# A change to a kernel

A Trainium2 kernel in raw Bass. Each change is traced through the code before it is run; then its result is given, and at the end why.

## The inputs

From the reference program:

~~~python
D_MODEL = 2048
BATCH = 1
SEQ = 256
DEPTH = 1
CHUNK = 64
D_MIX = D_MODEL
D_MLSTM = D_MIX // 2
MLSTM_HEADS = 4
MLSTM_HEAD_DIM = D_MLSTM // MLSTM_HEADS
D_LRU = D_MIX - D_MLSTM
LRU_BLOCKS = 8
LRU_BLOCK_DIM = D_LRU // LRU_BLOCKS
LRU_CONV = 4
LRU_C = 8.0
D_FF = 5632
FFN_CONV = 3
EPS = 1e-6
PROJ_COLS = 4 * D_MLSTM + 2 * MLSTM_HEADS + 2 * D_LRU
kernel_name = "hymba_mlstm_rglru_convffn"
_drawn_inputs = setup_inputs
def setup_inputs(seed: int = 0) -> dict:
    key = jax.random.key(seed)
    ks = jax.random.split(key, 24)
    f32 = jnp.float32
    def nrm(k, shape, scale):
        return jax.random.normal(k, shape, f32) * scale
    x = jax.random.normal(ks[0], (BATCH, SEQ, D_MODEL), f32)
    norm_mix_g = 1.0 + nrm(ks[1], (DEPTH, D_MODEL), 0.02)
    w_in = nrm(ks[2], (DEPTH, D_MODEL, PROJ_COLS), D_MODEL ** -0.5)
    i_bias = nrm(ks[3], (DEPTH, MLSTM_HEADS), 0.1)
    f_bias = jnp.linspace(3.0, 6.0, MLSTM_HEADS, dtype=f32)[None, :] + nrm(ks[4], (DEPTH, MLSTM_HEADS), 0.1)
    b_gate_m = jnp.concatenate([i_bias, f_bias], axis=-1)
    mlstm_norm_g = 1.0 + nrm(ks[5], (DEPTH, MLSTM_HEADS, MLSTM_HEAD_DIM), 0.02)
    lru_conv_w = nrm(ks[6], (DEPTH, LRU_CONV, D_LRU), LRU_CONV ** -0.5)
    lru_conv_b = nrm(ks[7], (DEPTH, D_LRU), 0.01)
    lru_wa = nrm(ks[8], (DEPTH, LRU_BLOCKS, LRU_BLOCK_DIM, LRU_BLOCK_DIM), LRU_BLOCK_DIM ** -0.5)
    lru_ba = nrm(ks[9], (DEPTH, D_LRU), 0.01)
    lru_wx = nrm(ks[10], (DEPTH, LRU_BLOCKS, LRU_BLOCK_DIM, LRU_BLOCK_DIM), LRU_BLOCK_DIM ** -0.5)
    lru_bx = nrm(ks[11], (DEPTH, D_LRU), 0.01)
    u = jax.random.uniform(ks[12], (DEPTH, D_LRU), f32, 0.9, 0.999)
    a_base = u ** (1.0 / LRU_C)
    lru_lambda = jnp.log(a_base) - jnp.log1p(-a_base)
    w_out = nrm(ks[13], (DEPTH, D_MIX, D_MODEL), D_MIX ** -0.5)
    norm_ffn_g = 1.0 + nrm(ks[14], (DEPTH, D_MODEL), 0.02)
    w_up = nrm(ks[15], (DEPTH, D_MODEL, 2 * D_FF), D_MODEL ** -0.5)
    ffn_conv_w = nrm(ks[16], (DEPTH, FFN_CONV, D_FF), FFN_CONV ** -0.5)
    ffn_conv_b = nrm(ks[17], (DEPTH, D_FF), 0.01)
    w_down = nrm(ks[18], (DEPTH, D_FF, D_MODEL), D_FF ** -0.5)
    norm_final_g = 1.0 + nrm(ks[19], (D_MODEL,), 0.02)
    return {"x": x, "norm_mix_g": norm_mix_g, "w_in": w_in, "b_gate_m": b_gate_m,
            "mlstm_norm_g": mlstm_norm_g, "lru_conv_w": lru_conv_w, "lru_conv_b": lru_conv_b,
            "lru_wa": lru_wa, "lru_ba": lru_ba, "lru_wx": lru_wx, "lru_bx": lru_bx,
            "lru_lambda": lru_lambda, "w_out": w_out, "norm_ffn_g": norm_ffn_g, "w_up": w_up,
            "ffn_conv_w": ffn_conv_w, "ffn_conv_b": ffn_conv_b, "w_down": w_down,
            "norm_final_g": norm_final_g}
def setup_inputs(seed=0):
    import zlib
    import numpy as np
    out = dict(_drawn_inputs(seed))
    spreads = {}
    factors = {'norm_mix_g': 3.001,
     'mlstm_norm_g': 18.877,
     'lru_conv_b': 3.18,
     'lru_ba': 39.115,
     'lru_bx': 29.799,
     'norm_ffn_g': 3.978,
     'ffn_conv_b': 24.074,
     'norm_final_g': 8.469}
    for name, (base, spread) in spreads.items():
        noise = np.random.default_rng([zlib.crc32(name.encode()), seed]).standard_normal(out[name].shape)
        drawn = base * np.exp(spread * noise) if base else spread * noise
        out[name] = __import__('jax').numpy.asarray(drawn.astype(out[name].dtype))
    for name, factor in factors.items():
        out[name] = (out[name] * factor).astype(out[name].dtype)
    return out
~~~

## The kernel

This version passes the check below. Parts that the changes do not touch are left out, as marked.

~~~python
from contextlib import ExitStack
import concourse.bass as bass
from concourse import mybir
F32 = mybir.dt.float32
F32R = mybir.dt.float32r
ALU = mybir.AluOpType
ACT = mybir.ActivationFunctionType
P = 128
D = 2048
S = 256
KT = D // P
ROWS = S // P
H = 4
# ... lines 14 to 18 left out
D_FF = 5632
FT = D_FF // P
# ... lines 21 to 23 left out
RING = 4
CH = 4
COLS = 256
HALF = CH * COLS
BANK = 512
MIX_GROUPS = 6
OUT_BODIES = KT // RING
UP_ITERS = D_FF // COLS
DOWN_BODIES = FT // RING
G_MIX = 0
G_OUT = G_MIX + H * MIX_GROUPS
G_UP = G_OUT + 2 * OUT_BODIES
G_DOWN = G_UP + 2 * UP_ITERS
G_END = G_DOWN + 2 * DOWN_BODIES
NOT_BANKED = 2 * OUT_BODIES
# ... lines 39 to 46 left out
PAR_GATE = PAR_FFN + FT * FFN_PAR
NPAR = PAR_GATE + 1
F_ROW = 32
# ... lines 50 to 55 stand in the diff
    def __init__(self, sem, base, names):
        self.sem, self.base, self.names = sem, base, names.split()
        self.n = len(self.names)
    def after(self, name, i=0):
# ... lines 60 to 66 stand in the diff
        def sb(name, shape, dt=F32, where=ctx):
            return where.enter_context(nc.sbuf_tensor(name, shape, dt))
        xres = sb("xres", [P, ROWS, D])
        xn = sb("xn", [P, ROWS, D])
# ... lines 71 to 73 left out
        aT = sb("aT", [P, RING, 2, S], F32R)
        par = sb("par", [P, NPAR])
        cst = sb("cst", [P, NCONST])
# ... lines 77 to 83 stand in the diff
        gate_cols = ExitStack()
        gwh = sb("gwh", [P, KT, P], F32R, where=gate_cols)
        gwl = sb("gwl", [P, KT, P], F32R, where=gate_cols)
        gate_cols.close()
        mixer = ExitStack()
        mixT = sb("mixT", [P, KT, S], where=mixer)
# ... lines 90 to 97 stand in the diff
        den = sb("den", [P, S], where=mixer)
        hT = sb("hT", [P, 2, S], where=mixer)
        hsq = sb("hsq", [P, 2, S], where=mixer)
# ... lines 101 to 114 left out
        hg = sb("hg", [P, 2 * H], where=mixer)
        gates = ExitStack()
        grow = sb("grow", [64, S], where=gates)
        gtmp = sb("gtmp", [64, S], where=gates)
        logf = sb("logf", [H, S], where=gates)
        fsum = sb("fsum", [H, S], where=gates)
        gdif = sb("gdif", [H, S], where=gates)
        neg = sb("neg", [H, 2, S], where=gates)
# ... lines 123 to 125 left out
        act = sb("act", [P, FT, S], where=ffn)
        fg = sb("fg", [P, 2, S + FTAPS - 1], where=ffn)
        fc = sb("fc", [P, 2, S], where=ffn)
        fs = sb("fs", [P, 2, S], where=ffn)
        fu = sb("fu", [P, 2, S], where=ffn)
        ffn.close()
        ps = ctx.enter_context(nc.psum_tensor("ps", [P, 8, BANK], F32))
        B_SC, B_R, B_PV, B_DEN = 4, 5, 6, 7
        B_I = B_SC
        x_landed = [sem(f"x_landed{n}") for n in range(2 * ROWS)]
        par_landed = sem("par_landed")
# ... lines 137 to 142 stand in the diff
        unit_used = sem("unit_used")
        group_free = sem("group_free")
        half_copied = sem("half_copied")
        a_hi_ready = sem("a_hi_ready")
        a_lo_ready = sem("a_lo_ready")
        stored = sem("stored")
# ... lines 149 to 175 stand in the diff
        def after(eng, steps, name, i=0):
            eng.wait_ge(steps.sem, steps.after(name, i))
        def did(ins, steps, name, seen={}):
            key = id(steps)
            assert steps.names[seen.get(key, 0) % steps.n] == name, (name, steps.names[seen.get(key, 0) % steps.n])
            seen[key] = seen.get(key, 0) + 1
            ins.then_inc(steps.sem, 1)
        block = ctx.enter_context(nc.Block())
        @block.sync
        def _(sp):
            xv = x.rearrange("a (r p) (c d) -> (a r) c p d", p=P, c=2)
            for c in range(2):
                for r in range(ROWS):
                    sp.dma_start(xres[:, r, c * HALF:(c + 1) * HALF], xv[r, c]).then_inc(x_landed[c * ROWS + r], 16)
            def load(group, s, src, dst):
                sp.wait_ge(lo_ready, group * RING + s + 1)
                sp.dma_start(dst, src).then_inc(raw_landed[s], 16)
# ... lines 193 to 198 left out
            def load_body(group, weights, b, half):
                rows = weights.rearrange("(b s p) n -> s p b n", s=RING, p=P)
# ... lines 201 to 206 left out
            def load_head(i, last):
                g0 = i * MIX_GROUPS + 2
                for g, col in enumerate((COL_V, COL_O, COL_XR, COL_GR)):
                    load_group(g0 + g, in_v, i * COLS + col)
                    if g == 1:
                        sp.wait_ge(pe_step, E1.after("lru", i - 1))
                        for n, view in enumerate((wa_v, wx_v)):
                            sp.dma_start(lru_w[:, :, n, :], view[bass.ds(i, 1)].rearrange("i k b j -> k (i b) j")).then_inc(lru_w_landed, 16)
# ... lines 215 to 225 left out
            with sp.Fori(0, UP_ITERS) as j:
                for g in range(2):
                    load_group(j * 2 + (G_UP + g), up_v, j * COLS + g * D_FF)
# ... lines 229 to 240 stand in the diff
            def act_fn(out_, in_, fn=ACT.Copy, **kw):
                return sc.activation(out_, in_, fn, **kw)
            def round_units(group, slots=range(RING)):
                for s in slots:
                    act_e.wait_ge(raw_landed[s], group * 16 + 16)
                    act_e.wait_ge(unit_used, group * RING + s + 1)
                    act_fn(w[:, s, :, 0, :], raw[:, s, :].rearrange("p (c n) -> p c n", c=CH)).then_inc(hi_ready, 1)
            def round_tiles(src, first, slots=range(RING)):
                for s in slots:
                    act_fn(aT[:, s, 0, :], src[:, bass.ds(first + s, 1), :].rearrange("p a n -> p (a n)")).then_inc(a_hi_ready, 1)
            def copy_half(group, pair, dst):
                act_e.wait_ge(unit_used, group * RING + 2 * RING)
                act_fn(dst, ps[:, 2 * pair:2 * pair + 2, 0:COLS]).then_inc(half_copied, 1)
            def squares(A, half, landed):
                for r in range(ROWS):
                    landed(r)
                    cols = slice(half * HALF, (half + 1) * HALF)
                    n = SSQ + half * ROWS + r
                    did(act_fn(xn[:, r, cols], xres[:, r, cols], ACT.Square, accum_out=small[:, n:n + 1]), A, f"sq{half}_{r}")
            def warm_sqrt(A):
                did(act_fn(small[:, WARM:WARM + 1], small[:, C_EPS:C_EPS + 1], ACT.Sqrt), A, "warm")
# ... lines 262 to 267 stand in the diff
                    kt = 2 * b + n
                    ins = act_fn(xT[:, kt, 0, :], ps[:, 4 + b % 4, n * S:(n + 1) * S],
                                 scale=par[:, gains + kt:gains + kt + 1])
                did(ins, A, f"t{b}")
            after(act_e, V0, "start")
# ... lines 273 to 280 stand in the diff
                round_units(0, [s])
            act_e.wait_ge(gate_landed, 16)
            did(act_fn(gwh[:], gw), A0, "gw_hi")
# ... lines 284 to 290 left out
            did(act_fn(grow[:], ps[0:64, B_SC, 0:S]), A0, "gate_half")
            after(act_e, V0, "f_abs")
            did(act_fn(gtmp[F_ROW:F_ROW + H], gtmp[F_ROW:F_ROW + H], ACT.Exp), A0, "f_exp")
# ... lines 294 to 308 stand in the diff
                after(act_e, E1, "pv", i)
                did(act_fn(hsq[:].rearrange("p a t -> p (a t)"), ps[:, B_PV, :], ACT.Square), A1, "hsq")
                round_units(g0 + 3)
                copy_half(g0 + 2, 0, xr[:, :, TAPS - 1:])
                after(act_e, V1, "hvar", i)
                did(act_fn(rstd_h[:], rstd_h[:], ACT.Sqrt, bias=small[:, C_TINY:C_TINY + 1]), A1, "rms_std")
# ... lines 315 to 320 stand in the diff
                               bias=lp[:, 0, bass.ds(i * 2 + n, 1)]), A1, f"r_tanh{n}")
                for n in range(2):
                    did(act_fn(ig[:, n, :], ps[:, B_I, n * S:(n + 1) * S], ACT.Tanh, scale=0.5,
                               bias=lp[:, 1, bass.ds(i * 2 + n, 1)]), A1, f"i_tanh{n}")
                after(act_e, A1, "r_tanh1", i)
                for n in range(2):
                    did(act_fn(lruA[:, n, :], rg[:, n, :], ACT.Exp, scale=lp[:, 2, bass.ds(i * 2 + n, 1)],
                               bias=lp[:, 2, bass.ds(i * 2 + n, 1)]), A1, f"lru_a{n}")
                for n in range(2):
# ... lines 330 to 337 stand in the diff
                if not last:
                    round_units(g0 + 5)
                after(act_e, V1, "gq", i)
# ... lines 341 to 348 left out
            def contraction(src, first_group, bodies, A, V):
                for half in range(2):
                    base = first_group + half * bodies + 1
                    if half == 1:
                        for s in range(RING):
                            round_units(base, [s])
                            round_tiles(src, RING, [s])
                        warm_sqrt(A)
                        squares(A, 0, lambda r: after(act_e, V, f"out0_{r}"))
                    with act_e.Fori(half, bodies - 1) as b:
                        for s in range(RING):
                            round_units(b + base, [s])
                            round_tiles(src, b * RING + RING, [s])
                    for s in range(RING):
                        if base + bodies - 1 < G_END:
                            round_units(base + bodies - 1, [s])
                        if half == 0:
                            round_tiles(src, 0, [s])
# ... lines 367 to 373 stand in the diff
                copy_half(group, 0, fg[:, :, FTAPS - 1:])
                after(act_e, V3, "c1_2", j)
                did(act_fn(fs[:], fc[:], ACT.Silu), A3, "silu")
            round_units(G_UP + 1)
            gate_post(G_UP, 0)
            with act_e.Fori(0, UP_ITERS - 1) as j:
                round_units(j * 2 + (G_UP + 2))
                act_e.wait_ge(dve_step, V3.after("act", j - 1))
# ... lines 382 to 389 left out
            contraction(act, G_DOWN, DOWN_BODIES, A4, V4)
            squares(A4, 1, lambda r: after(act_e, V4, f"out1_{r}"))
            std(A4, V4)
# ... lines 393 to 399 stand in the diff
            def split_units(group, slots=range(RING)):
                for s in slots:
                    dve.wait_ge(hi_ready, group * RING + s + 1)
                    v.tensor_tensor(w[:, s, :, 1, :], raw[:, s, :].rearrange("p (c n) -> p c n", c=CH),
                                    w[:, s, :, 0, :], ALU.subtract).then_inc(lo_ready, 1)
            def split_tiles(src, first, count, slots=range(RING)):
                for s in slots:
                    dve.wait_ge(a_hi_ready, count + s + 1)
                    v.tensor_tensor(aT[:, s, 1, :], src[:, bass.ds(first + s, 1), :].rearrange("p a n -> p (a n)"),
                                    aT[:, s, 0, :], ALU.subtract).then_inc(a_lo_ready, 1)
            def add_half(n, pair, dst):
                dve.wait_ge(half_copied, n + 1)
                v.tensor_tensor(dst, ps[:, 2 * pair:2 * pair + 2, COLS:2 * COLS], dst, ALU.add).then_inc(group_free, 1)
            def norm_scale(A, V):
# ... lines 414 to 418 left out
                after(dve, A, "std")
                did(v.reciprocal(small[:, RSTD:RSTD + ROWS], small[:, STD:STD + ROWS]), V, "rstd")
                after(dve, V, "rstd")
# ... lines 422 to 431 stand in the diff
                    kt = 2 * b + n
                    ins = v.scalar_tensor_tensor(out=xT[:, kt, 1, :], in0=ps[:, 4 + b % 4, n * S:(n + 1) * S],
                                                 scalar=par[:, gains + kt:gains + kt + 1], in1=xT[:, kt, 0, :],
                                                 op0=ALU.mult, op1=ALU.subtract)
                did(ins, V, f"t{b}")
            v.memset(small[:], 0.0).then_inc(lo_ready, RING)
            dve.wait_ge(lo_ready, RING)
            v.memset(small[:, C_EPS + 1:C_EPS + 2], 0.0).then_inc(group_free, FREE_AT_START)
            v.memset(ones[:], 1.0)
# ... lines 441 to 447 stand in the diff
                split_units(0, [s])
            after(dve, A0, "gw_hi")
            did(v.tensor_tensor(gwl[:], gw, gwh[:], ALU.subtract), V0, "gw_lo")
# ... lines 451 to 462 left out
            did(v.tensor_scalar(lp[:, 0:2, :], lru_par[:, 5:7, :], 0.5, None, ALU.mult), V0, "half_bias")
            after(dve, V0, "half_bias")
            did(v.tensor_scalar(lp[:, 3, :], lp[:, 3, :], LRU_C / 2, None, ALU.mult), V0, "nc_col")
            did(v.tensor_scalar(hg[:], par[:, PAR_HEAD:PAR_HEAD + 2 * H], 0.5, None, ALU.mult), V0, "hg")
# ... lines 467 to 470 left out
            did(v.tensor_tensor(grow[:], ps[0:64, B_SC, S:2 * S], grow[:], ALU.add), V0, "gate_sum")
            after(dve, V0, "gate_sum")
            did(v.tensor_scalar(grow[:], grow[:], par[0:64, PAR_GATE:PAR_GATE + 1], None, ALU.add), V0, "gate_bias")
            after(dve, V0, "gate_bias")
            did(v.tensor_scalar(gtmp[frow], grow[frow], -1.0, None, ALU.mult), V0, "f_neg")
            after(dve, V0, "f_neg")
            did(v.tensor_tensor(gtmp[frow], gtmp[frow], grow[frow], ALU.min), V0, "f_abs")
# ... lines 478 to 482 left out
            did(v.tensor_tensor_scan(fsum[:], one_row, logf[:], 0.0, ALU.mult, ALU.add), V0, "fsum")
            after(dve, V0, "fsum")
            did(v.tensor_tensor(gdif[:], grow[0:H], fsum[:], ALU.subtract), V0, "gdif")
            after(dve, V0, "gdif")
            did(v.tensor_tensor_scan(logf[:], one_row, gdif[:], 0.0, ALU.mult, ALU.max), V0, "cmax")
            after(dve, V0, "cmax")
            did(v.tensor_scalar(neg[:, 0, :], logf[:], -1.0, None, ALU.mult), V0, "neg_M")
            after(dve, V0, "neg_M")
            did(v.tensor_tensor(neg[:, 1, :], neg[:, 0, :], fsum[:], ALU.subtract), V0, "neg_m")
            after(dve, V0, "neg_m")
            did(v.tensor_scalar(neg[:, 1, :], neg[:, 1, :], FLOOR_LN, None, ALU.min), V0, "neg_clip")
            split_units(2)
            add_half(1, 1, kT[:])
# ... lines 496 to 504 stand in the diff
                g0 = i * MIX_GROUPS + 2
                def lpar(n, k):
# ... lines 507 to 517 stand in the diff
                did(v.scalar_tensor_tensor(out=pT[:], in0=ps[:, B_SC, 0:3 * P], scalar=DH ** -0.5, in1=decay[:],
                                           op0=ALU.mult, op1=ALU.mult), V1, "pT")
                split_units(g0 + 2)
# ... lines 521 to 527 stand in the diff
                chain("den")
                did(v.scalar_tensor_tensor(out=den[:], in0=den[:], scalar=EPS, in1=den[:], op0=ALU.mult, op1=ALU.mult), V1, "dsq")
                split_units(g0 + 3)
# ... lines 531 to 551 left out
                chain("og")
                for n in range(2):
                    did(v.scalar_tensor_tensor(out=mixT[:, bass.ds(i * 2 + n, 1), :].rearrange("p a t -> p (a t)"),
# ... lines 555 to 560 stand in the diff
                did(v.tensor_tensor(lruH[:], lruA[:], lruA[:], ALU.mult), V1, "asq")
                after(dve, A1, "lru_t1", i)
# ... lines 563 to 570 stand in the diff
                for n in range(2):
                    did(v.tensor_tensor_scan(lruH[:, n, :], lruA[:, n, :], lruU[:, n, :], 0.0, ALU.mult, ALU.add),
                        V1, f"scan{n}")
# ... lines 574 to 585 left out
                did(v.scalar_tensor_tensor(out=mixT[:, bass.ds(i * 2 + 2 * H, 2), :], in0=gr2[:], scalar=0.5, in1=lruH[:],
                                           op0=ALU.mult, op1=ALU.mult), V1, "mixl")
                if not last:
# ... lines 589 to 604 stand in the diff
                    if half == 1:
# ... lines 606 to 613 stand in the diff
                            split_tiles(src, b * RING + RING, b * RING + tiles, [s])
                    for s in range(RING):
                        if base + bodies - 1 < G_END:
# ... lines 617 to 625 stand in the diff
            did(v.memset(fg[:, :, 0:FTAPS - 1], 0.0), V2, "fpad")
            after(dve, V2, "fpad")
            def gate_post(n, j):
# ... lines 629 to 647 left out
            n_up = G_UP - NOT_BANKED
            split_units(G_UP + 1)
            gate_post(n_up, 0)
            with dve.Fori(0, UP_ITERS - 1) as j:
# ... lines 652 to 654 left out
                gate_post(j * 2 + (n_up + 2), j + 1)
            for s in range(RING):
# ... lines 657 to 683 stand in the diff
                did(nc.gpsimd.tensor_tensor(xn[:, r, 0:HALF], xres[:, r, 0:HALF], gfin[:, 0:HALF], ALU.mult), L4, f"xg{r}")
# ... lines 685 to 693 stand in the diff
                    for r in range(ROWS):
                        kt = 2 * b + n
                        ins = nc.tensor.transpose(ps[:, 4 + b % 4, n * S + r * P:n * S + (r + 1) * P],
                                                  xn[:, r, kt * P:(kt + 1) * P], ident)
                        if V is V0 and b == 0 and n == 0 and r == 0:
                            ins.then_inc(unit_used, RING)
                did(ins, E, f"t{b}")
            def unit(g, s, pair, rows_out=False):
                pe.wait_ge(lo_ready, g * RING + (s + 1 + RING))
                for c in range(CH):
                    kt = s * CH + c
                    for n in range(2):
                        full, rest = ps[:, 2 * pair + n, :], ps[:, 2 * pair + n, COLS:2 * COLS]
                        cut = slice(n * P, (n + 1) * P)
                        if rows_out:
                            mm(full, xT[:, kt, 0, cut], w[:, s, c, :, :].rearrange("p a n -> p (a n)"),
                               start=kt == 0, stop=False)
                            ins = mm(rest, xT[:, kt, 1, cut], w[:, s, c, 0, :], start=False, stop=kt == KT - 1)
                        else:
                            mm(full, w[:, s, c, 0, cut], xT[:, kt, :, :].rearrange("p a n -> p (a n)"),
                               start=kt == 0, stop=False)
                            ins = mm(rest, w[:, s, c, 1, cut], xT[:, kt, 0, :], start=False, stop=kt == KT - 1)
                ins.then_inc(unit_used, 1)
            def group(g, n_banked, pair, rows_out=False):
# ... lines 718 to 747 stand in the diff
                pe.wait_ge(group_free, freed(g0 - 1))
                after(pe, V1, "arg1", i)
                pe.wait_ge(act_step, A1.after("i_tanh1", i - 1))
                for n in range(2):
                    mm(ps[:, B_SC, 0:S], kT[:, n, 0:P], qT[:, n, :], start=n == 0, stop=n == 1)
                for n in range(2):
                    ins = mm(ps[:, B_SC, S:S + P], kT[:, n, P:S], qT[:, n, P:S], start=n == 0, stop=n == 1)
# ... lines 755 to 758 left out
                for n in range(2):
                    cut = slice(n * P, (n + 1) * P)
                    mm(ps[:, B_PV, n * S:(n + 1) * S], vN[:, 0, cut], pT[:, 0:S], start=True, stop=False)
                    mm(ps[:, B_PV, n * S + P:(n + 1) * S], vN[:, 1, cut], pT[:, S:S + P], start=False, stop=True)
# ... lines 763 to 773 stand in the diff
                    if s == 2:
                        after(pe, V1, f"conv1_{TAPS - 1}", i)
                        pe.wait_ge(lru_w_landed, i * 32 + 32)
                        for bank, k in ((B_R, 0), (B_I, 1)):
                            for n in range(2):
                                ins = mm(ps[:, bank, n * S:(n + 1) * S], lru_w[:, n, k, :], xc[:, n, :], start=True, stop=True)
                        did(ins, E1, "lru")
                if not last:
                    group(g0 + 4, g0 + 4, 0)
                    group(g0 + 5, g0 + 5, 1)
# ... lines 784 to 790 stand in the diff
                        pe.wait_ge(group_free, banked_before + FREE_AT_START)
                    def body(b, first=False, last=False):
                        for s in range(RING):
                            n_unit = b * RING + s
                            pe.wait_ge(lo_ready, n_unit + ((first + half * bodies) * RING + 1 + RING))
                            pe.wait_ge(a_lo_ready, n_unit + (count + half * bodies * RING + 1))
                            for r in range(ROWS):
                                cut = slice(r * P, (r + 1) * P)
                                for a_part, w_part in ((0, 0), (0, 1), (1, 0)):
                                    for n in range(2):
                                        ins = mm(ps[:, bank0 + 2 * r + n, :], aT[:, s, a_part, cut],
# ... lines 802 to 821 stand in the diff
    import concourse.bacc as bacc
    from concourse.bass_utils import run_bass_kernel_spmd
    a = {k: np.asarray(v) for k, v in inputs.items()}
    def cols(v, n):
# ... lines 826 to 832 left out
    par = np.concatenate([cols(a["norm_mix_g"][0], KT), cols(a["norm_ffn_g"][0], KT),
                          cols(a["mlstm_norm_g"][0].reshape(-1), 2 * H),
                          lru.reshape(P, -1), ffn.reshape(P, -1), bias], axis=1)
    gate = np.zeros((P, KT, P), np.float32)
    gate_cols = a["w_in"][0][:, 4 * D_M:4 * D_M + 2 * H].reshape(KT, P, 2 * H).transpose(1, 0, 2)
    gate[:, :, 0:H] = gate_cols[:, :, :H]
    gate[:, :, F_ROW:F_ROW + H] = gate_cols[:, :, H:]
# ... lines 840 to 850 stand in the diff
        in_map[f"{name}_dram"] = np.ascontiguousarray(array)
        args.append(nc.dram_tensor(f"{name}_dram", array.shape, F32, kind="ExternalInput").ap())
# ... lines 853 to 856 left out
~~~

## The check

Each version is built for the chip and then run in the instruction-level simulator with its race detector on. The run must end, and the outputs must be finite and agree with the reference within bounds. A version can fail by a data race, a semaphore race, a deadlock, NaN or inf, wrong values, a read of memory that it has not written, or a refusal by the build. The simulator fills memory that was never written with NaN and refuses most reads of bytes that still belong to an earlier tile.

## Change 1, to the kernel above

~~~diff
--- before.py
+++ after.py
@@ -50,6 +50,7 @@
 C_ID, C_TRI = 0, P
 NCONST = 2 * P
 SSQ, VAR, STD, C_EPS, RSTD, WARM, C_TINY = 0, 4, 6, 8, 10, 12, 13
+WARM_UP = 24
 TINY = 1e-34
 FLOOR_LN = 47.0
 class Steps:
@@ -60,7 +61,7 @@
         return i * self.n + (self.base + self.names.index(name) + 1)
     def end(self, iterations=1):
         return self.base + self.n * iterations
-def hybrid_block(nc, x, w_in, w_out, w_up, w_down, wa, wx, gate_w, par_in, const_in, sel_in, gfin_in, out):
+def hybrid_block(nc, x, w_in, w_out, w_up, w_down, wa, wx, gate_w, par_in, const_in, gfin_in, out):
     with ExitStack() as ctx:
         def sem(name):
             return ctx.enter_context(nc.semaphore(name))
@@ -77,7 +78,6 @@
         gfin = sb("gfin", [P, D])
         small = sb("small", [P, 16])
         ones = sb("ones", [P, P])
-        sel = sb("sel", [H, H, P])
         ident = cst[:, C_ID:C_ID + P]
         tri = cst[:, C_TRI:C_TRI + P]
         gw = gfin[:].rearrange("p (k n) -> p k n", k=KT)
@@ -90,8 +90,7 @@
         qT = sb("qT", [P, 2, S], where=mixer)
         kT = sb("kT", [P, 2, S], where=mixer)
         vN = sb("vN", [P, ROWS, DH], where=mixer)
-        negM = sb("negM", [P, H, S], where=mixer)
-        floor = sb("floor", [P, H, S], where=mixer)
+        bc = sb("bc", [P, H, 2, S], where=mixer)
         gcol = sb("gcol", [P, ROWS, H], where=mixer)
         decay = sb("decay", [P, 3 * P], where=mixer)
         pT = sb("pT", [P, 3 * P], where=mixer)
@@ -137,6 +136,7 @@
         gate_landed = sem("gate_landed")
         gfin_landed = sem("gfin_landed")
         lru_w_landed = sem("lru_w_landed")
+        bc_landed = sem("bc_landed")
         raw_landed = [sem(f"raw_landed{s}") for s in range(RING)]
         hi_ready = sem("hi_ready")
         lo_ready = sem("lo_ready")
@@ -149,27 +149,29 @@
         act_step, dve_step, pe_step, pool_step = sem("act_step"), sem("dve_step"), sem("pe_step"), sem("pool_step")
         stats_act = "warm sq0_0 sq0_1 sq1_0 sq1_1 std "
         stats_dve = "ssum var rstd "
-        xn_steps = " ".join(f"xn{r}_{c}" for c in range(4) for r in range(ROWS)) + " "
+        xn_steps = "xn0 xn1 xn2 xn3 "
         tr_steps = " ".join(f"t{b}" for b in range(KT // 2)) + " "
+        y_steps = "y0_0 y0_1 y1_0 y1_1"
         out_steps = "out0_0 out0_1 out1_0 out1_1 "
-        A0 = Steps(act_step, 0, stats_act + tr_steps + "gw_hi lam_exp lam_ln gate_half f_exp f_ln floor0 floor1 floor2 floor3")
+        A0 = Steps(act_step, 0, stats_act + xn_steps + tr_steps + "gw_hi lam_exp lam_ln gate_half f_exp f_ln floor")
         V0 = Steps(dve_step, 0, "start " + stats_dve + xn_steps + tr_steps + "gw_lo lam_neg lam_abs lam_relu softplus c_col"
-                   " half_bias nc_col hg gate_sum gate_bias f_neg f_abs logf fsum gdif cmax neg_M neg_m neg_clip gcol0 gcol1"
-                   " negM0 negM1 negM2 negM3 pads")
-        E0 = Steps(pe_step, 0, tr_steps + "gates gcol0 gcol1 bc0 bc1 bc2 bc3")
+                   " half_bias nc_col hg gate_sum gate_bias f_neg f_abs logf fsum gdif cmax neg_M neg_m neg_clip gcol0 gcol1 pads")
+        E0 = Steps(pe_step, 0, tr_steps + "gates gcol0 gcol1")
         A1 = Steps(act_step, A0.end(), "decay hsq rms_std o_tanh r_tanh0 r_tanh1 i_tanh0 i_tanh1 lru_a0 lru_a1 lru_t0 lru_t1 lru_s g_tanh")
         V1 = Steps(dve_step, V0.end(), "arg0 arg1 pT dneg den dsq hvar"
                    " conv0_0 conv1_0 conv0_1 conv1_1 conv0_2 conv1_2 conv0_3 conv1_3 rstd og mix0 mix1"
                    " ux asq w u scan0 scan1 gsq gp gq gh mixl")
         E1 = Steps(pe_step, E0.end(), "scores pv rms lru")
-        L1 = Steps(pool_step, 0, "mask0 mask1")
-        A2 = Steps(act_step, A1.end(H), stats_act + tr_steps)
+        L1 = Steps(pool_step, 0, "mask0 mask1 nsq")
+        EO = Steps(pe_step, E1.end(H), "row0_0 row0_1")
+        A2 = Steps(act_step, A1.end(H), stats_act + xn_steps + tr_steps)
         V2 = Steps(dve_step, V1.end(H), out_steps + stats_dve + xn_steps + tr_steps + "fpad")
-        E2 = Steps(pe_step, E1.end(H), tr_steps)
+        E2 = Steps(pe_step, EO.end(), tr_steps)
         A3 = Steps(act_step, A2.end(), "silu")
         V3 = Steps(dve_step, V2.end(), "c0_0 c1_0 c0_1 c1_1 c0_2 c1_2 act")
-        A4 = Steps(act_step, A3.end(UP_ITERS), stats_act + "y0 y1")
-        V4 = Steps(dve_step, V3.end(UP_ITERS), out_steps + stats_dve + "y0 y1")
+        ED = Steps(pe_step, E2.end(), "row0_0 row0_1")
+        A4 = Steps(act_step, A3.end(UP_ITERS), stats_act + y_steps)
+        V4 = Steps(dve_step, V3.end(UP_ITERS), out_steps + stats_dve + y_steps)
         L4 = Steps(pool_step, L1.end(H), "xg0 xg1")
         def freed(n):
             return n + (1 + FREE_AT_START)
@@ -229,12 +231,14 @@
             for half in range(2):
                 with sp.Fori(0, DOWN_BODIES) as b:
                     load_body(b + (G_DOWN + half * DOWN_BODIES), w_down, b, half)
-            yv = out.rearrange("a (r p) (c d) -> (a r) c p d", p=P, c=2)
-            for c, steps in ((0, A4), (1, V4)):
-                for r in range(ROWS):
-                    after(sp, steps, f"y{r}")
-                    sp.dma_start(yv[r, c], xn[:, r, c * HALF:(c + 1) * HALF]).then_inc(stored, 16)
-            sp.wait_ge(stored, 16 * ROWS * 2)
+            yv = out.rearrange("a (r p) (c d) -> (a r) c p d", p=P, d=BANK)
+            for r in range(ROWS):
+                for n in range(2):
+                    for half, steps in ((0, A4), (1, V4)):
+                        after(sp, steps, f"y{r}_{n}")
+                        c = half * 2 + n
+                        sp.dma_start(yv[r, c], xn[:, r, c * BANK:(c + 1) * BANK]).then_inc(stored, 16)
+            sp.wait_ge(stored, 16 * ROWS * D // BANK)
         @block.scalar
         def _(act_e):
             sc = nc.scalar
@@ -262,6 +266,12 @@
             def std(A, V):
                 after(act_e, V, "var")
                 did(act_fn(small[:, STD:STD + ROWS], small[:, VAR:VAR + ROWS], ACT.Sqrt), A, "std")
+            def normalise(A, V):
+                std(A, V)
+                after(act_e, V, "rstd")
+                for c in range(4):
+                    cols = slice(c * BANK, (c + 1) * BANK)
+                    did(act_fn(xn[:, 1, cols], xres[:, 1, cols], scale=small[:, RSTD + 1:RSTD + 2]), A, f"xn{c}")
             def transposed_hi(A, E, gains, b):
                 after(act_e, E, f"t{b}")
                 for n in range(2):
@@ -273,8 +283,8 @@
             warm_sqrt(A0)
             for half in range(2):
                 squares(A0, half, lambda r: act_e.wait_ge(x_landed[half * ROWS + r], 16))
-            std(A0, V0)
-            act_e.wait_ge(par_landed, 48)
+            normalise(A0, V0)
+            act_e.wait_ge(par_landed, 32)
             for s in range(RING):
                 transposed_hi(A0, E0, PAR_GMIX, 2 * s)
                 transposed_hi(A0, E0, PAR_GMIX, 2 * s + 1)
@@ -294,15 +304,14 @@
             after(act_e, A0, "f_exp")
             did(act_fn(gtmp[F_ROW:F_ROW + H], gtmp[F_ROW:F_ROW + H], ACT.Ln, bias=1.0), A0, "f_ln")
             round_units(2)
+            after(act_e, V0, "neg_clip")
+            did(act_fn(neg[:, 1, :], neg[:, 1, :], ACT.Exp), A0, "floor")
             copy_half(1, 1, kT[:])
-            for h in range(H):
-                after(act_e, E0, f"bc{h}")
-                did(act_fn(floor[:, h, :], ps[:, 4 + h, S:2 * S], ACT.Exp), A0, f"floor{h}")
             def head(i, last):
                 g0 = i * MIX_GROUPS + 2
+                round_units(g0 + 1)
                 after(act_e, V1, "arg1", i)
                 did(act_fn(decay[:], decay[:], ACT.Exp), A1, "decay")
-                round_units(g0 + 1)
                 copy_half(g0, 0, vN[:])
                 round_units(g0 + 2)
                 copy_half(g0 + 1, 1, oT[:])
@@ -315,6 +324,8 @@
                 act_e.wait_ge(group_free, freed(g0 + 1))
                 did(act_fn(oT[:], oT[:], ACT.Tanh, scale=0.5), A1, "o_tanh")
                 round_units(g0 + 4, range(3))
+                if last:
+                    round_tiles(mixT, 0)
                 after(act_e, E1, "lru", i)
                 for n in range(2):
                     did(act_fn(rg[:, n, :], ps[:, B_R, n * S:(n + 1) * S], ACT.Tanh, scale=0.5,
@@ -330,8 +341,6 @@
                     did(act_fn(lruT[:, n, :], rg[:, n, :], ACT.Tanh, scale=lp[:, 3, bass.ds(i * 2 + n, 1)],
                                bias=lp[:, 3, bass.ds(i * 2 + n, 1)]), A1, f"lru_t{n}")
                 round_units(g0 + 4, range(3, RING))
-                if last:
-                    round_tiles(mixT, 0)
                 after(act_e, V1, "w", i)
                 did(act_fn(lruT[:], lruT[:], ACT.Sqrt, scale=0.25), A1, "lru_s")
                 copy_half(g0 + 3, 1, gr[:])
@@ -367,7 +376,7 @@
             after(act_e, V1, "mixl", H - 1)
             contraction(mixT, G_OUT, OUT_BODIES, A2, V2)
             squares(A2, 1, lambda r: after(act_e, V2, f"out1_{r}"))
-            std(A2, V2)
+            normalise(A2, V2)
             for b in range(KT // 2):
                 transposed_hi(A2, E2, PAR_GFFN, b)
             def gate_post(group, j):
@@ -393,7 +402,9 @@
             after(act_e, V4, "rstd")
             for r in range(ROWS):
                 after(act_e, L4, f"xg{r}")
-                did(act_fn(xn[:, r, 0:HALF], xn[:, r, 0:HALF], scale=small[:, RSTD + r:RSTD + r + 1]), A4, f"y{r}")
+                for n in range(2):
+                    cols = slice(n * BANK, (n + 1) * BANK)
+                    did(act_fn(xn[:, r, cols], xn[:, r, cols], scale=small[:, RSTD + r:RSTD + r + 1]), A4, f"y{r}_{n}")
         @block.vector
         def _(dve):
             v = nc.vector
@@ -422,10 +433,8 @@
             def normalise(A, V):
                 norm_scale(A, V)
                 for c in range(4):
-                    for r in range(ROWS):
-                        cols = slice(c * BANK, (c + 1) * BANK)
-                        did(v.tensor_scalar(xn[:, r, cols], xres[:, r, cols], small[:, RSTD + r:RSTD + r + 1], None, ALU.mult),
-                            V, f"xn{r}_{c}")
+                    cols = slice(c * BANK, (c + 1) * BANK)
+                    did(v.tensor_scalar(xn[:, 0, cols], xres[:, 0, cols], small[:, RSTD:RSTD + 1], None, ALU.mult), V, f"xn{c}")
             def transposed_lo(A, V, gains, b):
                 after(dve, A, f"t{b}")
                 for n in range(2):
@@ -441,7 +450,7 @@
             v.memset(small[:, C_TINY:C_TINY + 1], TINY)
             did(v.memset(small[:, C_EPS:C_EPS + 1], EPS), V0, "start")
             normalise(A0, V0)
-            dve.wait_ge(par_landed, 48)
+            dve.wait_ge(par_landed, 32)
             for s in range(RING):
                 transposed_lo(A0, V0, PAR_GMIX, 2 * s)
                 transposed_lo(A0, V0, PAR_GMIX, 2 * s + 1)
@@ -496,9 +505,6 @@
             for r in range(ROWS):
                 after(dve, E0, f"gcol{r}")
                 did(v.tensor_copy(gcol[:, r, :], ps[:, 5 + r, 0:H]), V0, f"gcol{r}")
-            for h in range(H):
-                after(dve, A0, f"floor{h}")
-                did(v.tensor_copy(negM[:, h, :], ps[:, 4 + h, 0:S]), V0, f"negM{h}")
             did(v.memset(xr[:, :, 0:TAPS - 1], 0.0), V0, "pads")
             after(dve, V0, "pads")
             def head(i, last):
@@ -507,11 +513,10 @@
                     return par[:, bass.ds(i * (2 * LRU_PAR) + (PAR_LRU + n * LRU_PAR + k), 1)]
                 def chain(name):
                     after(dve, V1, name, i)
-                minus_m = negM[:, bass.ds(i, 1), :].rearrange("p a t -> p (a t)")
-                did(v.tensor_scalar(decay[:, 0:S], minus_m, gcol[:, 0, bass.ds(i, 1)], 0.0, ALU.add, ALU.min), V1, "arg0")
-                did(v.tensor_scalar(decay[:, S:S + P], negM[:, bass.ds(i, 1), P:S].rearrange("p a t -> p (a t)"),
+                split_units(g0 + 1)
+                did(v.tensor_scalar(decay[:, 0:S], bc[:, bass.ds(i, 1), 0, :].rearrange("p a t -> p (a t)"), gcol[:, 0, bass.ds(i, 1)], 0.0, ALU.add, ALU.min), V1, "arg0")
+                did(v.tensor_scalar(decay[:, S:S + P], bc[:, bass.ds(i, 1), 0, P:S].rearrange("p a t -> p (a t)"),
                                     gcol[:, 1, bass.ds(i, 1)], 0.0, ALU.add, ALU.min), V1, "arg1")
-                split_units(g0 + 1)
                 add_half(g0, 0, vN[:])
                 after(dve, L1, "mask1", i)
                 after(dve, E1, "scores", i)
@@ -521,7 +526,7 @@
                 add_half(g0 + 1, 1, oT[:])
                 after(dve, E1, "pv", i)
                 did(v.scalar_tensor_tensor(out=den[:], in0=ps[:, B_DEN, 0:S], scalar=-1.0,
-                                           in1=floor[:, bass.ds(i, 1), :].rearrange("p a t -> p (a t)"),
+                                           in1=bc[:, bass.ds(i, 1), 1, :].rearrange("p a t -> p (a t)"),
                                            op0=ALU.mult, op1=ALU.max), V1, "dneg")
                 chain("dneg")
                 did(v.tensor_tensor(den[:], ps[:, B_DEN, 0:S], den[:], ALU.max), V1, "den")
@@ -555,6 +560,8 @@
                                                in0=hT[:, n, :], scalar=hg[:, bass.ds(i * 2 + n, 1)], in1=rstd_h[:],
                                                op0=ALU.mult, op1=ALU.mult), V1, f"mix{n}")
                 split_units(g0 + 4, range(3))
+                if last:
+                    split_tiles(mixT, 0, 0)
                 after(dve, A1, "i_tanh1", i)
                 did(v.scalar_tensor_tensor(out=lruU[:], in0=ig[:], scalar=1.0, in1=xc[:], op0=ALU.add, op1=ALU.mult), V1, "ux")
                 after(dve, A1, "lru_a1", i)
@@ -563,8 +570,6 @@
                 chain("asq")
                 did(v.scalar_tensor_tensor(out=lruT[:], in0=lruH[:], scalar=1.0, in1=lruT[:], op0=ALU.add, op1=ALU.mult), V1, "w")
                 split_units(g0 + 4, range(3, RING))
-                if last:
-                    split_tiles(mixT, 0, 0)
                 after(dve, A1, "lru_s", i)
                 did(v.tensor_tensor(lruU[:], lruU[:], lruT[:], ALU.mult), V1, "u")
                 chain("u")
@@ -589,16 +594,21 @@
                     add_half(g0 + 4, 0, qT[:])
                     split_units(g0 + 6)
                     add_half(g0 + 5, 1, kT[:])
+            dve.wait_ge(bc_landed, 16 * H)
             with dve.Fori(0, H - 1) as i:
                 head(i, False)
             head(H - 1, True)
-            def add_residual(V, half):
+            def add_residual(V, E, half, used):
                 for r in range(ROWS):
+                    if r == 0:
+                        after(dve, E, f"row0_{half}")
+                    else:
+                        dve.wait_ge(unit_used, used)
                     cols = slice(half * HALF, (half + 1) * HALF)
                     bank = 4 * (1 - half) + 2 * r
                     did(v.tensor_tensor(xres[:, r, cols], ps[:, bank:bank + 2, :].rearrange("p a n -> p (a n)"),
                                         xres[:, r, cols], ALU.add), V, f"out{half}_{r}")
-            def contraction(src, first_group, bodies, count, V):
+            def contraction(src, first_group, bodies, count, V, E):
                 for half in range(2):
                     base = first_group + half * bodies + 1
                     tiles = count + half * bodies * RING + RING
@@ -606,8 +616,7 @@
                         for s in range(RING):
                             split_units(base, [s])
                             split_tiles(src, RING, tiles, [s])
-                        dve.wait_ge(unit_used, base * RING)
-                        add_residual(V, 0)
+                        add_residual(V, E, 0, base * RING)
                     with dve.Fori(half, bodies - 1) as b:
                         for s in range(RING):
                             split_units(b + base, [s])
@@ -617,9 +626,8 @@
                             split_units(base + bodies - 1, [s])
                         if half == 0:
                             split_tiles(src, 0, tiles + (bodies - 1) * RING, [s])
-                dve.wait_ge(unit_used, (first_group + 2 * bodies) * RING + RING)
-                add_residual(V, 1)
-            contraction(mixT, G_OUT, OUT_BODIES, 0, V2)
+                add_residual(V, E, 1, (first_group + 2 * bodies) * RING + RING)
+            contraction(mixT, G_OUT, OUT_BODIES, 0, V2, EO)
             normalise(A2, V2)
             for b in range(KT // 2):
                 transposed_lo(A2, V2, PAR_GFFN, b)
@@ -657,27 +665,32 @@
                 split_units(G_DOWN, [s])
                 split_tiles(act, 0, 2 * KT, [s])
             up_post(n_up + 2 * UP_ITERS - 1, UP_ITERS - 1)
-            contraction(act, G_DOWN, DOWN_BODIES, 2 * KT, V4)
+            contraction(act, G_DOWN, DOWN_BODIES, 2 * KT, V4, ED)
             dve.wait_ge(gfin_landed, 16)
             norm_scale(A4, V4)
             for r in range(ROWS):
-                cols = slice(HALF, 2 * HALF)
-                did(v.scalar_tensor_tensor(out=xn[:, r, cols], in0=xres[:, r, cols], scalar=small[:, RSTD + r:RSTD + r + 1],
-                                           in1=gfin[:, cols], op0=ALU.mult, op1=ALU.mult), V4, f"y{r}")
+                for n in range(2):
+                    cols = slice(HALF + n * BANK, HALF + (n + 1) * BANK)
+                    did(v.scalar_tensor_tensor(out=xn[:, r, cols], in0=xres[:, r, cols], scalar=small[:, RSTD + r:RSTD + r + 1],
+                                               in1=gfin[:, cols], op0=ALU.mult, op1=ALU.mult), V4, f"y{r}_{n}")
         @block.gpsimd
         def _(pool):
             pool.dma_start(cst[:], const_in).then_inc(par_landed, 16)
             pool.dma_start(par[:], par_in).then_inc(par_landed, 16)
-            pool.dma_start(sel[:], sel_in).then_inc(par_landed, 16)
             pool.wait_ge(x_landed[2 * ROWS - 1], 16)
             pool.dma_start(gw, gate_w.rearrange("p (k n) -> p k n", k=KT)).then_inc(gate_landed, 16)
-            after(pool, V0, "gw_lo")
-            pool.dma_start(gfin[:], gfin_in.to_broadcast([P, D])).then_inc(gfin_landed, 16)
-            pool.wait_ge(par_landed, 48)
+            pool.wait_ge(par_landed, 32)
+            after(pool, A0, "floor")
+            for h in range(H):
+                pool.dma_start(bc[:, h], neg[h:h + 1].to_broadcast([P, 2, S])).then_inc(bc_landed, 16)
             with pool.Fori(0, H) as i:
                 after(pool, A1, "decay", i)
                 for n, col in enumerate((0, S)):
                     did(nc.gpsimd.tensor_tensor(decay[:, col:col + P], decay[:, col:col + P], tri, ALU.mult), L1, f"mask{n}")
+                after(pool, A1, "hsq", i)
+                did(nc.gpsimd.tensor_tensor(hsq[:, 0, :], hsq[:, 0, :], hsq[:, 1, :], ALU.add), L1, "nsq")
+            after(pool, V0, "gw_lo")
+            pool.dma_start(gfin[:], gfin_in.to_broadcast([P, D])).then_inc(gfin_landed, 16)
             pool.wait_ge(gfin_landed, 16)
             for r in range(ROWS):
                 after(pool, A4, f"sq0_{r}")
@@ -685,9 +698,9 @@
         @block.tensor
         def _(pe):
             mm = nc.tensor.matmul
-            def transpose_bank(V, E, b):
-                for r in range(ROWS):
-                    after(pe, V, f"xn{r}_{b // 2}")
+            def transpose_bank(A, V, E, b):
+                after(pe, V, f"xn{b // 2}")
+                after(pe, A, f"xn{b // 2}")
                 if b >= 4:
                     after(pe, V, f"t{b - 4}")
                 for n in range(2):
@@ -718,30 +731,30 @@
                 pe.wait_ge(group_free, n_banked + 1)
                 for s in range(RING):
                     unit(g, s, pair, rows_out)
-            def first_group(V, E, g, n_banked):
+            def first_group(A, V, E, g, n_banked):
                 for b in range(4):
-                    transpose_bank(V, E, b)
+                    transpose_bank(A, V, E, b)
                 pe.wait_ge(group_free, n_banked + 1)
                 for s in range(RING):
                     after(pe, V, f"t{2 * s + 1}")
                     unit(g, s, 0)
                     if s < 2:
-                        transpose_bank(V, E, 2 * s + 4)
-                        transpose_bank(V, E, 2 * s + 5)
-            pe.wait_ge(par_landed, 48)
-            first_group(V0, E0, 0, 0)
+                        transpose_bank(A, V, E, 2 * s + 4)
+                        transpose_bank(A, V, E, 2 * s + 5)
+            after(pe, V0, "start")
+            for _ in range(WARM_UP):
+                mm(ps[:, B_DEN, 0:P], ones[:], ones[:], start=True, stop=True)
+            pe.wait_ge(par_landed, 32)
+            first_group(A0, V0, E0, 0, 0)
             after(pe, V0, "gw_lo")
             for kt in range(KT):
                 mm(ps[:, B_SC, :], gwh[:, kt, :], xT[:, kt, :, :].rearrange("p a n -> p (a n)"), start=kt == 0, stop=False)
                 ins = mm(ps[:, B_SC, S:2 * S], gwl[:, kt, :], xT[:, kt, 0, :], start=False, stop=kt == KT - 1)
             did(ins, E0, "gates")
             group(1, 1, 1)
-            after(pe, V0, "neg_clip")
+            after(pe, V0, "gdif")
             for r in range(ROWS):
                 did(nc.tensor.transpose(ps[:, 5 + r, 0:H], gdif[:, r * P:(r + 1) * P], cst[0:H, C_ID:C_ID + H]), E0, f"gcol{r}")
-            after(pe, V0, "gcol1")
-            for h in range(H):
-                did(mm(ps[:, 4 + h, :], sel[:, h, :], neg[:].rearrange("p a t -> p (a t)"), start=True, stop=True), E0, f"bc{h}")
             def head(i, last):
                 g0 = i * MIX_GROUPS + 2
                 group(g0, g0, 0, rows_out=True)
@@ -763,11 +776,9 @@
                 mm(ps[:, B_DEN, 0:S], ones[:], pT[:, 0:S], start=True, stop=False)
                 did(mm(ps[:, B_DEN, P:S], ones[:], pT[:, S:S + P], start=False, stop=True), E1, "pv")
                 group(g0 + 2, g0 + 2, 0)
-                after(pe, A1, "hsq", i)
+                after(pe, L1, "nsq", i)
                 after(pe, V1, "den", i)
-                for n in range(2):
-                    ins = mm(ps[:, B_DEN, S:2 * S], ones[:], hsq[:, n, :], start=n == 0, stop=n == 1)
-                did(ins, E1, "rms")
+                did(mm(ps[:, B_DEN, S:2 * S], ones[:], hsq[:, 0, :], start=True, stop=True), E1, "rms")
                 pe.wait_ge(group_free, g0 + (3 + 1))
                 for s in range(RING):
                     unit(g0 + 3, s, 1)
@@ -784,7 +795,7 @@
             with pe.Fori(0, H - 1) as i:
                 head(i, False)
             head(H - 1, True)
-            def contraction(first, bodies, count, banked_before):
+            def contraction(first, bodies, count, banked_before, E):
                 for half in range(2):
                     bank0 = 4 * (1 - half)
                     if half == 1:
@@ -802,20 +813,22 @@
                                                  w[:, s, 2 * n:2 * n + 2, w_part, :],
                                                  start=first and s == 0 and a_part == 0 and w_part == 0,
                                                  stop=last and s == RING - 1 and a_part == 1)
+                                if last and s == RING - 1 and r == 0:
+                                    did(ins, E, f"row0_{half}")
                             ins.then_inc(unit_used, 1)
                     body(0, first=True)
                     with pe.Fori(1, bodies - 1) as b:
                         body(b)
                     body(bodies - 1, last=True)
             after(pe, A1, "i_tanh1", H - 1)
-            contraction(G_OUT, OUT_BODIES, 0, G_OUT)
+            contraction(G_OUT, OUT_BODIES, 0, G_OUT, EO)
             n_up = G_UP - NOT_BANKED
-            first_group(V2, E2, G_UP, n_up)
+            first_group(A2, V2, E2, G_UP, n_up)
             with pe.Fori(0, UP_ITERS - 1) as j:
                 group(j * 2 + (G_UP + 1), j * 2 + (n_up + 1), 1)
                 group(j * 2 + (G_UP + 2), j * 2 + (n_up + 2), 0)
             group(G_DOWN - 1, n_up + 2 * UP_ITERS - 1, 1)
-            contraction(G_DOWN, DOWN_BODIES, 2 * KT, G_DOWN - NOT_BANKED)
+            contraction(G_DOWN, DOWN_BODIES, 2 * KT, G_DOWN - NOT_BANKED, ED)
 _WEIGHTS = ["w_in", "w_out", "w_up", "w_down"]
 def kernel(**inputs):
     import numpy as np
@@ -840,11 +853,8 @@
     const = np.zeros((P, NCONST), np.float32)
     const[:, C_ID:C_ID + P] = np.eye(P)
     const[:, C_TRI:C_TRI + P] = np.triu(np.ones((P, P)))
-    sel = np.zeros((H, H, P), np.float32)
-    for h in range(H):
-        sel[h, h] = 1.0
     arrays = {"x": a["x"], **{n: a[n][0] for n in _WEIGHTS}, "wa": a["lru_wa"][0], "wx": a["lru_wx"][0],
-              "gate_w": gate.reshape(P, -1), "par": par, "const": const, "sel": sel, "gfin": a["norm_final_g"].reshape(1, D)}
+              "gate_w": gate.reshape(P, -1), "par": par, "const": const, "gfin": a["norm_final_g"].reshape(1, D)}
     nc = bacc.Bacc("TRN2", target_bir_lowering=False, num_devices=1)
     in_map, args = {}, []
     for name, array in arrays.items():
~~~

### Trace

1. The diff, hunk by hunk.
- Constants and signature: `WARM_UP = 24` is new; `sel_in` and `sel` are gone.
- SBUF: `negM` and `floor` become `bc` [P, H, 2, S]. Semaphore `bc_landed` is new.
- Step tables: `xn0..xn3` in A0, V0, A2, V2; one `floor`; `negM*` and `bc*` gone; `nsq` in L1; new EO and ED; `y{r}_{n}`.
- SP: eight stores of 512 columns, `stored` total changed.
- ACT: `normalise` writes `xn` row 1; `floor` works in place on `neg`; `round_units(g0 + 1)` precedes `decay`; the last head's `round_tiles` moves up; y is split.
- DVE: `xn` row 0 only; `bc` operands; `split_units(g0 + 1)` and the last head's `split_tiles` move up; `add_residual` waits per row.
- Pool: three loads become two, four broadcast DMAs, `nsq`, a later `gfin` load.
- PE: warm-up in bank 7, gcol transposes after `gdif`, no broadcast matmuls, one rms matmul, `row0_{half}` increments.
- Host: no `sel` array.

2. Do the step names match trace order, which `did` asserts? ACT: warm, sq0_0, sq0_1, sq1_0, sq1_1, std, xn0..3, t0..7, gw_hi, the lam steps, gate_half, f_exp, f_ln, floor: A0's order. A2 adds xn0..3 between std and t0. DVE: rstd, xn0..3, t0..7, and at the end gcol0, gcol1, pads. Pool: mask0, mask1, nsq. y loops r outside n on both engines, as `y_steps` does. Bases chain by `end`: E1.end(H) to EO, EO.end() to E2, E2.end() to ED. PE raises row0_0 and row0_1 in each contraction, between those phases. The tables agree.

3. Is `par_landed` still reachable? Two loads raise it to 32; ACT, DVE, Pool and PE all wait for 32 now. The argument order is x, four weights, wa, wx, gate_w, par, const, gfin, which equals the new signature. Closed.

4. Warm-up: who writes `ones` first? DVE does `v.memset(ones[:], 1.0)`, then the C_TINY memset, then the C_EPS memset that raises "start". PE waits `after(pe, V0, "start")`. The Trainium skill (PSUM page) says the VectorE queue is strict FIFO, and `start` is attached to the later instruction. It does not state that an earlier result is visible at that moment; the same DVE form (arg0 covered by arg1 alone) carries `decay` to ACT, which is the kernel's usual reliance. The write goes to `ps[:, 7, 0:P]`, f32, 128 columns, start and stop set. Bank 7 is next written by PE's transpose b = 3, and read only after t3. MATMULs complete in program order on PE, so no other engine meets the warm-up there.

5. The normalised rows of `xn` now have two writers. ACT writes row 1 after `after(act_e, V, "rstd")`; DVE reached rstd only after ACT's std, which follows all squares into `xn`. DVE writes row 0 after the same std. Different rows, so no overlap. PE waits `xn{b // 2}` on both. For b = 5, kt is 10 and 11, columns 1280 to 1535, inside chunk 2 = 5 // 2. The first is b = 0, chunk 0, the last b = 7, chunk 3. ACT's scale column RSTD + 1 is written by the reciprocal that DVE waited on before computing onwards, and ACT waits for that step. Row 1 of `xres` was either loaded under `x_landed` or added before ssum. Fine.

6. `bc`: who fills it before `arg0`? ACT waits neg_clip, exponentiates `neg[:, 1, :]` in place, raises floor. Pool waits A0 floor, then four DMAs read `neg[h:h+1].to_broadcast([P, 2, S])`. neg_M in slot 0 precedes neg_clip on DVE, so it is covered. The DMA destination `bc[:, h]` takes partitions from dim 0 and runs 512 contiguous floats per partition. The skill's DMA page says each destination element must be named once, and that a source may repeat; both hold. It does not say separately that an SBUF source may have partition step 0; that is a residual risk of this form. DVE waits `bc_landed` for 16 * 4 = 64, the total of all four DMAs, so no partial count satisfies it. One wait before the loop is enough, since `bc` is not rewritten.

7. Do values survive? Exp of the clipped value is at most e^47, about 2.6e20; dsq is about 1e-6 times 6.7e40, below 3.4e38. It is the same value as the exp after the matmul broadcast. Slot 0 is -M, slot 1 the floor, and `arg0` reads slot 0, `dneg` slot 1. Does `bc` alias something live? It stands in `mixer`, at the place and size of the two old buffers; the preceding gate columns take 16 KiB, exactly `mixT`'s 16 KiB. `neg` is in `gates` and its readers are done by `bc_landed`, long before the FFN buffers.

8. Startup deadlock? ACT: round_units(2), neg_clip, floor, copy_half(1). DVE: neg_clip, split_units(2), add_half(1), gcol copies, pads, bc wait. neg_clip needs neither floor nor copy_half(1). PE waits gdif, which DVE reaches earlier. No cycle. Banks 5 and 6 for gcol were last read for t5 and t6, and PE already waited V t7. Bank 4 was read by gate_sum, before gdif. With the bc matmuls gone, scores at i = 0 write bank 4 after arg1, which is later than both gcol copies.

9. Moved units in a head. At i = 0, g0 = 2: ACT's round_units(3) needs group 2's units used; PE starts `group(2, 2, 0)` without arg1, waiting `group_free` 3, which follows add_half of group 0. DVE's split_units(3) then needs only hi_ready. At i = 1, g0 = 8: group 8 needs group 6 freed, and add_half(6) stands at the previous head's end, before the new split. At i = 3, g0 = 20, PE's group 20 needs group 18 freed by the same line. Closed without a cycle.

10. `nsq`: ACT hsq after pv, Pool adds row 1 of `hsq` into row 0, PE waits nsq and multiplies row 0 with start and stop. The product sums the same 256 squares. Pool operands are all SBUF. Could ACT overwrite `hsq` at i + 1? Its wait is pv at i + 1, which PE issues after rms at i, itself after nsq at i. Pool reaches mask0 of i + 1 only after nsq of i, and nsq does not depend on the next decay. No cycle.

11. Last head: tiles 0 to 3 of `mixT` are mLSTM outputs of heads 0 and 1. ACT at i = 3 has waited V1 arg1 of head 3, so those writes are finished. Head 3 writes tiles 6, 7, 14, 15. ACT and DVE both place the tile work after three slots of group 24, and PE's units 0 to 2 of group 23 need neither. `a_hi_ready` 1 to 4 feed the four splits before i_tanh1. No circular wait.

12. `row0_{half}` sits on the last matmul of r = 0, with a_part 1 and n = 1. Banks for r = 0 in half 0 are 4 and 5, in half 1 0 and 1; DVE reads 4 and 5 when PE is already in the second half and writes banks 0 to 3, and it reads 0 and 1 while PE writes 2, 3. Collision needs the same bank, so none. `unit_used` goes on the r = 1 instruction, a different one. Row 1 in half 0 waits base * RING, the end of the first half; in half 1 all groups plus the initial RING. At half 1 DVE has already split a group whose rounding required PE to be in the second half, so row0_0 is met.

13. Tail: `d=BANK` gives c = 4; c = half * 2 + n matches columns of ACT (0 to 1023) and DVE (1024 to 2047). 16 * 2 * 2048 // 512 = 128 = eight DMAs times 16. The `gfin` load waits gw_lo, so the gate weights under that buffer are spent; DVE and Pool wait `gfin_landed`.

14. Weighing: no step leads to a failure. The riskiest new access is DVE's read of `bc` in `arg0`, closed by `dve.wait_ge(bc_landed, 16 * H)` with Pool's wait on A0 floor. What remains open is whether the builder takes the partition-broadcast SBUF source. The version should run to the end with agreeing outputs.

Verdict before the run: it passes the check (chance of passing: 84 in 100).

### Result

The version was refused by the build.

~~~text
ValueError: Cannot broadcast partition dimension for SBTensorHandle or PSumTensorHandle
  line 864, in kernel: hybrid_block(nc, *args, y)
  line 676, in hybrid_block: @block.gpsimd
  line 685, in _: pool.dma_start(bc[:, h], neg[h:h + 1].to_broadcast([P, 2, S])).then_inc(bc_landed, 16)
~~~

## Trying a fix

Steps 6 and 14 left this open. Line 685's `neg[h:h + 1].to_broadcast([P, 2, S])` repeats an SBUF partition, which the message forbids; line 676 only opens the Pool block. The repair needs a DRAM source, like `gfin_in`'s, stored completely before the four broadcasts read it.

~~~diff
--- before.py
+++ after.py
@@ -138,4 +138,6 @@
         lru_w_landed = sem("lru_w_landed")
         bc_landed = sem("bc_landed")
+        neg_stored = sem("neg_stored")
+        neg_rows = nc.dram_tensor("neg_rows", [H, 2 * S], F32, kind="Internal").ap()
         raw_landed = [sem(f"raw_landed{s}") for s in range(RING)]
         hi_ready = sem("hi_ready")
@@ -682,6 +684,8 @@
             pool.wait_ge(par_landed, 32)
             after(pool, A0, "floor")
+            pool.dma_start(neg_rows, neg[:].rearrange("p a t -> p (a t)")).then_inc(neg_stored, 16)
+            pool.wait_ge(neg_stored, 16)
             for h in range(H):
-                pool.dma_start(bc[:, h], neg[h:h + 1].to_broadcast([P, 2, S])).then_inc(bc_landed, 16)
+                pool.dma_start(bc[:, h].rearrange("p a t -> p (a t)"), neg_rows[h:h + 1, :].to_broadcast([P, 2 * S])).then_inc(bc_landed, 16)
             with pool.Fori(0, H) as i:
                 after(pool, A1, "decay", i)
~~~

The broadcast source is now a DRAM row of 512 floats, the same form as the `gfin` load. Pool stores all of `neg` after `floor` and waits for 16 before reading it back. `bc_landed` still totals 64, so the wait on DVE stays right. New risks are the internal DRAM tensor, one more semaphore, and faults that the build refusal hid. The traced order of the other moved lines holds, so a pass is likely. Chance of passing: 82 in 100.

The patched version failed with a data race.

~~~text
RaceCondition: Single-core race (core 0)
READ(w) without proper synchronization with prior op WRITE(w) which is Activation instruction #214, but this READ is only synchronized with Activation instructions through #209.
Prior Instruction I-1089 : ACT Activation wait:S[unit_used]>=100 out=[dt.float32r@w_set+6144:[[8192, 128], [512, 4], [1, 256]]] in=[dt.float32@raw_set+3072:[[4096, 128], [1, 1024]], 0, 1, 0] func=ActivationFunctionType.Copy  update:S[hi_ready]++1
Current Instruction I-4065 :  PE Matmult wait:S[a_lo_ready]>=4 out=[dt.float32@ps_set+2048:[[4096, 128], [1, 512]]] in=[dt.float32r@w_set+6144:[[8192, 128], [512, 2], [1, 256]], dt.float32r@aT_set+1536:[[2048, 128], [1, 128]]] start_tensor_calc=False stop_tensor_calc=False tile_size=(128, 128) tile_position=(0, 0) 
  Fi
~~~

### A second try, on top of the first

The first fault is gone, and one it hid shows; the message is cut at "Fi". I-1089 is ACT's rounding of slot 3 of group 24: 24 * 4 + 3 + 1 = 100. I-4065, in PE's contraction, reads those weights behind `a_lo_ready` 4. The `lo_ready` wait should demand 3 + 24 * 4 + 5 = 104, but `body`'s flag `first` shadows `contraction`'s group `first`: True gives 3 + 4 + 5 = 12, long passed. Before change 1 the tiles followed slot 3, so `a_lo_ready` covered it. The moved `round_tiles` and `split_tiles` precede it, leaving `i_tanh1` (#209, five operations before #214) as PE's last view of ACT. PE needs the intended count. Renaming the outer parameter supplies it for the G_DOWN call too and keeps the early tiles.

~~~diff
--- before.py
+++ after.py
@@ -800,5 +800,5 @@
                 head(i, False)
             head(H - 1, True)
-            def contraction(first, bodies, count, banked_before, E):
+            def contraction(g_first, bodies, count, banked_before, E):
                 for half in range(2):
                     bank0 = 4 * (1 - half)
@@ -808,5 +808,5 @@
                         for s in range(RING):
                             n_unit = b * RING + s
-                            pe.wait_ge(lo_ready, n_unit + ((first + half * bodies) * RING + 1 + RING))
+                            pe.wait_ge(lo_ready, n_unit + ((g_first + half * bodies) * RING + 1 + RING))
                             pe.wait_ge(a_lo_ready, n_unit + (count + half * bodies * RING + 1))
                             for r in range(ROWS):
~~~

Slot 3 now waits for `lo_ready` 104, which DVE raises only after `hi_ready` 100, so both parts of the weights are ordered before PE's read. The risk is a deadlock from the stronger wait. ACT's slot 3 needs only group 23 used, and DVE's split needs `lru_t1`; neither needs the contraction. Later bodies ask for groups that are split one round ahead. Other hidden races remain possible, yet a pass is likely. Chance of passing: 86 in 100.

The patched version passed the check.

The runs confirm both causes; the patched version was not run on a chip. The two patches together cure both faults: PE now waits for the split it reads, the G_DOWN call included. It gives up only the direct SBUF-to-SBUF broadcast. "The traced order of the other moved lines holds" was false: the tile work that step 11 follows had lost the order of PE's read of `w`. "ACT's slot 3 needs only group 23 used" is also false: `round_units` waits for `raw_landed[s]` too.

## Why change 1 failed

The rule is the builder's own: the partition dimension of an SBUF or PSUM handle cannot be broadcast, so a DMA source that `to_broadcast` repeats over partitions has to lie in DRAM. Before the change, `sel` and the matmuls into banks 4 to 7 spread these rows, and no DMA did. The DRAM route needs a wait between store and reads, because the Trainium skill (DMA page) orders a DMA after the one whose output it reads only by the completion semaphore.

The second fault has a rule of its own: a read on another engine needs a wait on a count that is raised, directly or through a chain of waits, after the write it depends on. A wait whose count was reached before that write does not order the read after it.

On a chip. The build refuses this version, so no program exists and nothing reaches a chip.

The trace in hindsight. Step 6 quoted the failing operand and called the partition step of 0 "a residual risk", and step 14 left it open, yet the verdict forecast a pass. The declaration of `neg` in SBUF against the DRAM `gfin_in` showed that the new source is not of the kind that the printed `gfin` load broadcasts.

Step 11 is incomplete. It looked for a circular wait and did not ask what still orders PE's read of `w` slot 3 once the tiles come first. Step 14's "no step leads to a failure" falls with both steps. The slip in `contraction` stood in the passing kernel already, hidden by the order of the splits; the first try's run showed it as a data race.

To carry over. When a matmul broadcast is replaced by a DMA, check whether the source broadcast over partitions is an SBUF handle, which the builder refuses, or a DRAM one. When work that raises a count moves ahead of a write which that count covered, find the wait that still covers the write, and compute its count with the names actually in scope.
